# A change to a kernel

A Trainium2 kernel in raw Bass. Each change is traced through the code before it is run; then its result is given, and at the end why.

## The inputs

From the reference program:

~~~python
D_MODEL = 1024
BATCH = 1
SEQ = 1024
DEPTH = 1
DEC_BATCH = 1
DEC_SEQ = 64
PAST_LEN = 1024
CHUNK = 64
HEAD_DIM = 64
N_HEADS = (D_MODEL // 2) // HEAD_DIM
ATT_DIM = N_HEADS * HEAD_DIM
CONV_DIM = D_MODEL // 2
CONV_W = 3
MIX_DIM = ATT_DIM + CONV_DIM
IN_DIM = 4 * ATT_DIM + N_HEADS + 4 * CONV_DIM
SPLIT_POINTS = (ATT_DIM, 2 * ATT_DIM, 3 * ATT_DIM, 4 * ATT_DIM, 4 * ATT_DIM + N_HEADS,
                4 * ATT_DIM + N_HEADS + CONV_DIM, 4 * ATT_DIM + N_HEADS + 2 * CONV_DIM,
                4 * ATT_DIM + N_HEADS + 3 * CONV_DIM)
Q_BLOCK = 128
ATTN_SCALE = HEAD_DIM ** -0.5
EPS = 1e-6
NEG = -1e30
kernel_name = "fox_shortconv_parallel_hybrid_step"
_drawn_inputs = setup_inputs
def setup_inputs(seed: int = 0) -> dict:
    key = jax.random.key(seed)
    ks = jax.random.split(key, 16)
    f32 = jnp.float32
    x_prompt = jax.random.normal(ks[0], (BATCH, SEQ, D_MODEL), f32)
    x_sample = jax.random.normal(ks[1], (DEC_BATCH, DEC_SEQ, D_MODEL), f32)
    cache_k = jax.random.normal(ks[2], (DEPTH, DEC_BATCH, PAST_LEN, N_HEADS, HEAD_DIM), f32)
    cache_v = jax.random.normal(ks[3], (DEPTH, DEC_BATCH, PAST_LEN, N_HEADS, HEAD_DIM), f32)
    cache_logf = jax.nn.log_sigmoid(3.0 + jax.random.normal(ks[4], (DEPTH, DEC_BATCH, PAST_LEN, N_HEADS), f32))
    state_conv = 0.5 * jax.random.normal(ks[5], (DEPTH, DEC_BATCH, CONV_W - 1, CONV_DIM), f32)
    norm_g = 1.0 + 0.01 * jax.random.normal(ks[6], (DEPTH, D_MODEL), f32)
    w_in = jax.random.normal(ks[7], (DEPTH, D_MODEL, IN_DIM), f32) * D_MODEL ** -0.5
    b_f = jax.random.uniform(ks[8], (DEPTH, N_HEADS), f32, minval=1.0, maxval=6.0)
    q_norm_g = 1.0 + 0.01 * jax.random.normal(ks[9], (DEPTH, HEAD_DIM), f32)
    k_norm_g = 1.0 + 0.01 * jax.random.normal(ks[10], (DEPTH, HEAD_DIM), f32)
    conv_w = jax.random.normal(ks[11], (DEPTH, CONV_W, CONV_DIM), f32) * CONV_W ** -0.5
    att_out_g = 1.0 + 0.01 * jax.random.normal(ks[12], (DEPTH, ATT_DIM), f32)
    conv_out_g = 1.0 + 0.01 * jax.random.normal(ks[13], (DEPTH, CONV_DIM), f32)
    w_out = jax.random.normal(ks[14], (DEPTH, MIX_DIM, D_MODEL), f32) * (0.5 * MIX_DIM ** -0.5)
    return {"x_prompt": x_prompt, "x_sample": x_sample, "cache_k": cache_k, "cache_v": cache_v,
            "cache_logf": cache_logf, "state_conv": state_conv, "norm_g": norm_g, "w_in": w_in,
            "b_f": b_f, "q_norm_g": q_norm_g, "k_norm_g": k_norm_g, "conv_w": conv_w,
            "att_out_g": att_out_g, "conv_out_g": conv_out_g, "w_out": w_out}
def setup_inputs(seed=0):
    import zlib
    import numpy as np
    out = dict(_drawn_inputs(seed))
    spreads = {}
    factors = {'cache_logf': 27.115,
     'state_conv': 9.285,
     'norm_g': 3.817,
     'q_norm_g': 8.0,
     'k_norm_g': 5.107,
     'att_out_g': 64.0,
     'conv_out_g': 64.0}
    for name, (base, spread) in spreads.items():
        noise = np.random.default_rng([zlib.crc32(name.encode()), seed]).standard_normal(out[name].shape)
        drawn = base * np.exp(spread * noise) if base else spread * noise
        out[name] = __import__('jax').numpy.asarray(drawn.astype(out[name].dtype))
    for name, factor in factors.items():
        out[name] = (out[name] * factor).astype(out[name].dtype)
    return out
~~~

## The kernel

This version passes the check below. Parts that the changes do not touch are left out, as marked.

~~~python
from contextlib import ExitStack
import concourse.bass as bass
from concourse import mybir
ALU = mybir.AluOpType
ACT = mybir.ActivationFunctionType
AX = mybir.AxisListType.X
F32 = mybir.dt.float32
F32R = mybir.dt.float32r
BF16 = mybir.dt.bfloat16
P = 128
DM = 1024
KD = DM // P
NH = 8
HD = 64
AD = NH * HD
CD = 512
CJ = CD // P
SEQ = 1024
NS = 64
PAST = 1024
TOK = SEQ + NS
NT = 9
PB = SEQ // P
NB = 2 * PB + 1
NEW = PB
EPS = 1e-6
CUTS = [(0, 384), (384, 384), (768, 320)]
COL_F = 4 * AD
COL_B, COL_C, COL_H, COL_G = (COL_F + NH + i * CD for i in range(4))
def rows(i):
    return P if i < PB else NS
def build(nc, x_prompt, x_sample, cache_k, cache_v, cache_logf, state_conv, norm_g, w_in, b_f,
          q_norm_g, k_norm_g, conv_w, att_out_g, conv_out_g, w_out, eye, future, upto,
# ... lines 34 to 36 left out
    with ctx:
        at = [16512]
        def keep(name, shape, dt):
            size = 2 if dt == BF16 else 4
            for n in shape[1:]:
                size *= n
            t = nc.alloc_sbuf_tensor_at(name, shape, dt, offset=at[0])
            at[0] += (size + 31) // 32 * 32
            return t
        ident = keep("ident", [P, P], F32)
        ident_r = keep("ident_r", [P, P], F32R)
# ... lines 48 to 75 left out
        total = keep("total", [P, NB, NH], F32)
        before = keep("before", [P, NB, NH], F32)
        neg_c = keep("neg_c", [P, NB, NH], F32)
        neg_c2 = keep("neg_c2", [P, NB, NH, 2], F32R)
# ... lines 80 to 93 left out
        stage = at[0]
        def place(first):
            spot = [first]
            def put(name, shape, dt):
                size = 4
                for n in shape[1:]:
                    size *= n
                t = nc.alloc_sbuf_tensor_at(name, shape, dt, offset=spot[0])
                spot[0] += (size + 31) // 32 * 32
                assert spot[0] <= 229368, (name, spot[0])
                return t
            return put, spot
        put, spot = place(early)
        xt = put("xt", [P, 2, DM], F32)
# ... lines 108 to 149 left out
        ps = ctx.enter_context(nc.psum_tensor("ps", [P, 8, 512], F32))
        ps_r = ps[:, :, :].bitcast(F32R)
        KQ_FIRST = (6, 0, 1, 2, 3, 4, 5)
        def kq_bank(h, g):
            return 6 if h else KQ_FIRST[g % len(KQ_FIRST)]
        def bank_kq(h, g):
            return ps[:, kq_bank(h, g), :].rearrange("p (b n) -> p b n", n=P)
        all_scores = ps[:, 0:4, :].rearrange("p b n -> p (b n)")
        STEPS = NT * NH
        CHUNKS = 5
        GROUPS = 13
        T_GROUPS = [[list(range(b, min(b + 4, i + 1))) for b in range(0, i + 1, 4)] for i in range(PB)] + [
            [list(range(8)), [8]]]
        T_BEFORE = [sum(len(g) for g in T_GROUPS[:i]) for i in range(NT)]
        T_HEAD = sum(len(g) for g in T_GROUPS)
        assert T_HEAD % 2 == 0 and 4 * GROUPS == 2 * (NB + NT)
        def item_shape(i):
            return (P, (i + 1) * P) if i < PB else (NS, PAST + NS)
        def scores(i):
            return all_scores[:, (i % 2) * 1024:] if i < PB else all_scores[:, 512:]
        def t_src(i, g):
            n = T_BEFORE[i] + g
            nb = len(T_GROUPS[i][g])
            if i < PB:
                return ps[:, 4 + n % 2, 0:nb * P].rearrange("p (b q) -> p b q", q=P)
            return ps[:, 4 + n % 2, :] if g == 0 else ps[0:NS, 4 + n % 2, 0:NS]
        def t_dst(i, g):
            t, b = pT[:, (i // 2) % 2, :], T_GROUPS[i][g]
            if i < PB:
                q0 = (i % 2) * P
                return t.rearrange("p (b q) -> p b q", q=256)[:, b[0]:b[-1] + 1, q0:q0 + P]
            return t[:, 0:8 * NS] if g == 0 else t[0:NS, 8 * NS:9 * NS]
        def takes_at(s):
            h, i = divmod(s, NT)
            if i == 0:
                return [(h - 1, 4)] if h else []
            return [(h, i // 2 - 1)] if i % 2 == 0 and s < STEPS else []
        def puts_at(s):
            h, i = divmod(s, NT)
            if i == 0:
                return [(h - 1, 3)] if h else []
            if s >= STEPS:
                return []
            return [(h, i // 2 - 1)] if i % 2 and i > 1 else [(h - 1, 4)] if i == 1 and h else []
        def kq_at(i):
            return [g for g in (2 * i - 2, 2 * i - 1) if 0 <= g < GROUPS]
        sems = {}
        def sem(name):
            if name not in sems:
                sems[name] = ctx.enter_context(nc.semaphore(name))
            return sems[name]
        s_const, s_first, s_wfl, s_ga, s_vpad, s_lastu2 = (sem(n) for n in "s_const s_first s_wfl s_ga s_vpad s_lastu2".split())
        s_x = [sem("s_x0"), sem("s_x1")]
        s_w = [sem(f"s_w{k}") for k in range(KD)]
        s_wf = sem("s_wf")
        s_cast = sem("s_cast")
        s_xsq, s_xrms, s_hn, s_hT, s_hhi, s_hlo = (sem(n) for n in "s_xsq s_xrms s_hn s_hT s_hhi s_hlo".split())
        s_whi, s_wlo, s_wlo_v, s_wused = sem("s_whi"), sem("s_wlo"), sem("s_wlo_v"), sem("s_wused")
        s_pn, s_ev, s_ss, s_rt, s_norm = (sem(n) for n in "s_pn s_ev s_ss s_rt s_norm".split())
        s_kst, s_vst = [sem("s_kst0"), sem("s_kst1")], [sem("s_vst0"), sem("s_vst1")]
        s_dv = sem("s_dv")
        s_ac = sem("s_ac")
        x_all = [x_prompt[0, i * P:(i + 1) * P, :] for i in range(PB)] + [x_sample[0]]
        k_dst = [k_prompt[0, 0, i * P:(i + 1) * P].rearrange("t h d -> t (h d)") for i in range(PB)] + [
            k_sample[0, 0].rearrange("t h d -> t (h d)")]
        v_dst = [v_prompt[0, 0, i * P:(i + 1) * P].rearrange("t h d -> t (h d)") for i in range(PB)] + [
            v_sample[0, 0].rearrange("t h d -> t (h d)")]
        y_dst = [y_prompt[0, i * P:(i + 1) * P, :] for i in range(PB)] + [y_sample[0]]
        w_rows = w_in[0].rearrange("(k p) n -> p k n", p=P)
        wo_rows = w_out[0].rearrange("(k p) n -> p k n", p=P)
        units = [("a", j, 3 * AD + j * P) for j in range(CJ)]
        for j in range(CJ):
            units += [("C", j, COL_C + j * P), ("h", j, COL_H + j * P), ("B", j, COL_B + j * P), ("g", j, COL_G + j * P)]
        UN = len(units)
        def unit_w(t, u):
            return t[:, (u % 2) * 1024:(u % 2 + 1) * 1024].rearrange("p (k n) -> p k n", k=KD)
        def low_made(c, k):
            if c == 0:
                return (s_wlo_v if k % 2 else s_wlo), k // 2 + 1
            return s_wlo, KD // 2 + (c - 1) * KD + k + 1
        block = ctx.enter_context(nc.Block())
        s_uw = [sem("s_uw0"), sem("s_uw1")]
# ... lines 232 to 236 left out
        s_khi, s_klo, s_ccol = (sem(n) for n in "s_khi s_klo s_ccol".split())
        s_pt, s_evA, s_evV = sem("s_pt"), sem("s_evA"), sem("s_evV")
        s_S, s_max, s_exp, s_T, s_Tcp = (sem(n) for n in "s_S s_max s_exp s_T s_Tcp".split())
        s_O, s_Ocp, s_Ot, s_att, s_rden = (sem(n) for n in "s_O s_Ocp s_Ot s_att s_rden".split())
# ... lines 241 to 247 left out
        WORDER = [4, 5, 6, 7, 0, 1, 2, 3]
        NCONST = 9
        @block.sync
        def _(sp):
            def load_x(i):
                if i >= 2:
                    sp.wait_ge(s_hn, i - 1)
                sp.dma_start(xt[0:rows(i), i % 2, :], x_all[i]).then_inc(s_x[i % 2], 16)
            def load_w(c, k):
                if c:
                    sp.wait_ge(*low_made(c - 1, k))
                sp.dma_start(w_raw[:, k * 512:(k + 1) * 512], w_rows[:, k, c * 512:(c + 1) * 512]).then_inc(s_w[k], 16)
# ... lines 260 to 303 left out
            for h in range(NH):
# ... lines 305 to 307 left out
                if h == 0:
                    sp.wait_ge(s_upe, 3 * UN)
                    sp.wait_ge(s_zss, CJ)
                elif h >= 2:
                    sp.wait_ge(s_O, CHUNKS * (h - 1))
                v = v_raw[:, h % 2]
# ... lines 314 to 316 left out
            def load_wo(n, k):
                b = WORDER[k]
                if n:
                    sp.wait_ge(s_wlo4, k + 1)
                elif k == 0:
                    sp.wait_ge(s_att, CHUNKS * NH)
                sp.dma_start(w_raw[:, k * 512:(k + 1) * 512], wo_rows[:, b, n * 512:(n + 1) * 512]).then_inc(s_wo[k], 16)
            def load_res(e):
                n, i = divmod(e, NT)
                if e >= 2:
                    sp.wait_ge(s_y1, e - 1)
                sp.dma_start(x_res[0:rows(i), e % 2, :], x_all[i][:, n * 512:(n + 1) * 512]).then_inc(s_xr[e % 2], 16)
            def store_y(e):
                n, i = divmod(e, NT)
                sp.wait_ge(s_y2, e + 1)
                sp.dma_start(y_dst[i][:, n * 512:(n + 1) * 512], y_out[0:rows(i), e % 2, :]).then_inc(s_yst[e % 2], 16)
# ... lines 333 to 349 left out
        def _(act):
            def square_x(i):
                r = rows(i)
                act.wait_ge(s_x[i % 2], 16 * (i // 2 + 1))
                act.activation(ps[0:r, 4:6, :].rearrange("p b n -> p (b n)"), xt[0:r, i % 2, :], ACT.Square,
                               accum_out=x_ss[0:r, i:i + 1]).then_inc(s_xsq, 1)
                act.wait_ge(s_xsq, i + 1)
                act.activation(x_rms[0:r, i:i + 1], x_ss[0:r, i:i + 1], ACT.Sqrt, scale=1.0 / DM,
                               bias=eps_c[0:r, :]).then_inc(s_xrms, 1)
            def w_high(c, k):
                act.wait_ge(s_w[k], 16 * (c + 1))
                if c:
                    if k < KD - 1:
                        act.wait_ge(s_wused, (c - 1) * (KD - 1) + k + 1)
                    else:
                        act.wait_ge(s_pn, c * NT)
                act.copy(w_hi[:, k * 512:(k + 1) * 512], w_raw[:, k * 512:(k + 1) * 512]).then_inc(s_whi, 1)
            def h_high(i):
                r = rows(i)
                act.wait_ge(s_hT, i + 1)
                act.copy(h_hi[:, :, i * P:i * P + r],
                         ps[:, 2 * (i % 2):2 * (i % 2) + 2, :].rearrange("p b (k t) -> p (b k) t", t=P)[:, :, 0:r]
                         ).then_inc(s_hhi, 1)
            def evict(c, i):
# ... lines 374 to 376 left out
                if c == 2:
                    if i >= 2:
                        act.wait_ge(s_vst[i % 2], 16 * (i // 2))
                    act.copy(v_out[0:r, i % 2, :], src).then_inc(s_ev, 1)
                    return
                if e >= 2:
                    act.wait_ge(s_ss, e - 1)
                act.copy((qn if c == 0 else kn)[0:r, i, :], src)
                act.activation(sq[0:r, e % 2, :], src, ACT.Square).then_inc(s_ev, 1)
            def root(e):
                r = rows(e % NT)
                act.wait_ge(s_ss, e + 1)
                act.activation(qk_rms[0:r, e, :], qk_ss[0:r, e, :], ACT.Sqrt, scale=1.0 / HD,
                               bias=eps_c[0:r, :]).then_inc(s_rt, 1)
# ... lines 391 to 427 left out
            def unit_high(u):
                act.wait_ge(s_uw[u % 2], 16 * (u // 2 + 1))
                act.wait_ge(s_pn, 3 * NT)
                if u >= 2:
                    act.wait_ge(s_upe, 3 * (u - 1))
                act.copy(unit_w(w_hi, u), unit_w(w_raw, u)).then_inc(s_uhi, 1)
# ... lines 434 to 442 left out
            for u, (kind, j, _) in enumerate(units):
                bank = 3 * (u % 2)
                if kind == "C":
                    if j:
                        act.wait_ge(s_zg, j)
                    for n, (t0, w) in enumerate(CUTS):
                        act.wait_ge(s_upe, 3 * u + n + 1)
                        act.copy(c_sb[:, t0:t0 + w], ps[:, bank + n, 0:w]).then_inc(s_uC, 1)
                if kind in "ag":
                    if kind == "g" and j:
                        act.wait_ge(s_zg, j)
                    if kind == "a" and j == 0:
                        act.wait_ge(s_ev, 3 * NT)
                        act.wait_ge(s_vst[0], 16 * 5)
                        act.wait_ge(s_vst[1], 16 * 4)
                        act.wait_ge(s_norm, 2 * NT)
                        act.wait_ge(s_fn, 1)
                    for n, (t0, w) in enumerate(CUTS):
                        act.wait_ge(s_upe, 3 * u + n + 1)
                        dst = silu_a[:, j, t0:t0 + w] if kind == "a" else g_cv[:, t0:t0 + w]
                        act.activation(dst, ps[:, bank + n, 0:w], ACT.Silu).then_inc(s_uA if kind == "a" else s_uG, 1)
                if kind == "B":
                    act.wait_ge(s_zv, 4 * (j + 1))
                    if j:
                        act.wait_ge(s_zss, j)
                    act.activation(z_sq[:, :], z_cv[:, :], ACT.Square).then_inc(s_zsq, 1)
                if u + 2 < UN:
                    unit_high(u + 2)
            def split_high(h):
                if h:
                    act.wait_ge(s_pt, GROUPS * h)
                else:
                    act.wait_ge(s_upe, 3 * UN)
                cols = slice(h * HD, (h + 1) * HD)
                act.copy(k_sp[:, 0:NT, 1, :], kn[:, :, cols]).then_inc(s_khi, 1)
                act.wait_ge(s_kr, 16 * (h + 1))
                act.copy(k_sp[:, NT:NB, 1, :], k_raw[:, :, :]).then_inc(s_khi, 1)
                act.copy(q_sp[:, :, 0:2, :], qn[:, :, cols].unsqueeze(2).to_broadcast([P, NT, 2, HD])).then_inc(s_khi, 1)
            def spread(h, g):
                if g % 2 == 0:
                    act.wait_ge(s_pt, GROUPS * h + g + 1)
                    if g == 0 and h >= 2:
                        act.wait_ge(s_S, NT * (h - 1))
                    act.copy(kqT[:, h % 2, 4 * g:4 * g + 4, :], bank_kq(h, g)).then_inc(s_evA, 1)
            def soft(h, i):
                act.wait_ge(s_max, NT * h + i + 1)
                if h or i >= 2:
                    act.wait_ge(s_T, T_HEAD * h + T_BEFORE[i - 1] if i else T_HEAD * (h - 1) + T_BEFORE[NT - 1])
                r, nk = item_shape(i)
                n = (NT * h + i) % 2
                act.activation(prob[0:r, n, 0:nk], scores(i)[0:r, 0:nk], ACT.Exp,
                               bias=neg_max[0:r, n:n + 1], accum_out=den[0:r, h % 2, i:i + 1]).then_inc(s_exp, 1)
            def o_take(h, c):
                w = 2 * P if c < 4 else NS
                act.wait_ge(s_O, CHUNKS * h + c + 1)
                if h or c:
                    act.wait_ge(s_Ot, CHUNKS * h + c)
                act.copy(o_sum[:, 0:w], ps[0:HD, 7, 0:w]).then_inc(s_Ocp, 1)
            split_high(0)
            for g in range(GROUPS):
                spread(0, g)
            act.wait_ge(s_zg, CJ)
            act.wait_ge(s_zss, CJ)
            soft(0, 0)
            split_high(1)
            for s in range(STEPS + 1):
                h, i = divmod(s, NT)
                if s < STEPS and h + 1 < NH:
                    for g in kq_at(i):
                        spread(h + 1, g)
                if s + 1 < STEPS:
                    soft(*divmod(s + 1, NT))
                for c_h, c in takes_at(s):
                    o_take(c_h, c)
                if s < STEPS and i == 7 and h + 2 < NH:
                    split_high(h + 2)
            act.wait_ge(s_att, CHUNKS * NH)
            def z_high(i):
                r = rows(i)
                act.copy(h_hi[:, CJ:KD, i * P:i * P + r], zg[:, :, i * P:i * P + r]).then_inc(s_zhi, 1)
            def wo_high(n, k):
                act.wait_ge(s_wo[k], 16 * (n + 1))
                if n and k < KD - 1:
                    act.wait_ge(s_wo_used, k + 1)
                elif n:
                    act.wait_ge(s_y, NT)
                act.copy(w_hi[:, k * 512:(k + 1) * 512], w_raw[:, k * 512:(k + 1) * 512]).then_inc(s_whi4, 1)
            def mix_high(i):
                r = rows(i)
                act.wait_ge(s_mf, i + 1)
                act.copy(h_hi[:, 0:CJ, i * P:i * P + r],
                         mix_f[:, i % 2, :].rearrange("p (j t) -> p j t", j=CJ)[:, :, 0:r]).then_inc(s_mhi, 1)
            z_high(0)
            for k in range(4):
                wo_high(0, k)
            mix_high(0)
            for k in range(4, KD):
                wo_high(0, k)
            act.wait_ge(s_zsum, 1)
            act.activation(z_rms[:, 0:PB], ps[:, 0, 0:2 * PB:2], ACT.Sqrt, scale=1.0 / CD, bias=eps_c[:, :]).then_inc(s_zrms, 1)
            act.activation(z_rms[0:NS, PB:NT], ps[0:NS, 0, 2 * PB:2 * PB + 1], ACT.Sqrt, scale=1.0 / CD,
                           bias=eps_c[0:NS, :]).then_inc(s_zrms, 1)
            for i in range(NT):
                r = rows(i)
                act.activation(a_sq[0:r, :], qn[0:r, i, :], ACT.Square, accum_out=a_ss[0:r, i:i + 1]).then_inc(s_asq, 1)
                act.wait_ge(s_asq, i + 1)
# ... lines 549 to 567 left out
            def split_low(h):
                cols = slice(h * HD, (h + 1) * HD)
                pool.wait_ge(s_khi, 3 * h + 1)
                pool.tensor_tensor(k_sp[:, 0:NT, 0, :], kn[:, :, cols], k_sp[:, 0:NT, 1, :].bitcast(F32), ALU.subtract).then_inc(s_klo, 1)
                pool.wait_ge(s_khi, 3 * h + 2)
                pool.tensor_tensor(k_sp[:, NT:NB, 0, :], k_raw[:, :, :], k_sp[:, NT:NB, 1, :].bitcast(F32), ALU.subtract).then_inc(s_klo, 1)
                pool.wait_ge(s_khi, 3 * h + 3)
                pool.tensor_tensor(q_sp[:, :, 2, :], qn[:, :, cols], q_sp[:, :, 0, :].bitcast(F32), ALU.subtract).then_inc(s_klo, 1)
# ... lines 576 to 583 left out
        def _(dve):
            done = [0]
            def link(ins):
                done[0] += 1
                ins.then_inc(s_dv, 1)
                dve.wait_ge(s_dv, done[0])
# ... lines 590 to 594 left out
            def normalise(i):
                r = rows(i)
                dve.wait_ge(s_xrms, i + 1)
                link(dve.reciprocal(x_inv[0:r, i:i + 1], x_rms[0:r, i:i + 1]))
                if i >= 2:
                    dve.wait_ge(s_hT, i - 1)
                dve.scalar_tensor_tensor(out=hn[0:r, i % 2, :], in0=xt[0:r, i % 2, :], scalar=x_inv[0:r, i:i + 1],
                                         in1=g_x[0:r, :], op0=ALU.mult, op1=ALU.mult).then_inc(s_hn, 1)
            def h_low(i):
                r = rows(i)
                dve.wait_ge(s_hhi, i + 1)
                cols = slice(i * P, i * P + r)
                dve.tensor_tensor(h_lo[:, :, cols],
                                  ps[:, 2 * (i % 2):2 * (i % 2) + 2, :].rearrange("p b (k t) -> p (b k) t", t=P)[:, :, 0:r],
                                  h_hi[:, :, cols].bitcast(F32), ALU.subtract).then_inc(s_hlo, 1)
            def sums(e):
                r = rows(e % NT)
                dve.wait_ge(s_ev, e + 1)
                dve.tensor_reduce(qk_ss[0:r, e, :], sq[0:r, e % 2, :].rearrange("p (h d) -> p h d", h=NH), AX,
                                  ALU.add).then_inc(s_ss, 1)
            def norm(e):
                c, i = divmod(e, NT)
                r = rows(i)
                t, g = (qn, g_q) if c == 0 else (kn, g_k)
                v = t[0:r, i, :].rearrange("p (h d) -> p h d", h=NH)
                dve.wait_ge(s_rt, e + 1)
                link(dve.reciprocal(qk_inv[0:r, e, :], qk_rms[0:r, e, :]))
                if c == 0:
                    link(dve.tensor_scalar(qk_inv[0:r, e, :], qk_inv[0:r, e, :], HD ** -0.5, None, ALU.mult))
                link(dve.tensor_tensor(v, v, qk_inv[0:r, e, :].unsqueeze(2).to_broadcast([r, NH, HD]), ALU.mult))
                dve.tensor_tensor(v, v, g[0:r, :].unsqueeze(1).to_broadcast([r, NH, HD]), ALU.mult).then_inc(s_norm, 1)
            dve.wait_ge(s_first, 32)
            def w_low(k):
                b = slice(k * 512, (k + 1) * 512)
                dve.wait_ge(s_whi, k + 1)
                dve.tensor_tensor(w_lo[:, b], w_raw[:, b], w_hi[:, b].bitcast(F32), ALU.subtract).then_inc(s_wlo_v, 1)
# ... lines 631 to 675 left out
            link(dve.tensor_copy(total[:, :, :], ps[:, 6, NB * NH:2 * NB * NH].rearrange("p (b h) -> p b h", h=NH)))
            dve.memset(before[:, 0, :], 0.0).then_inc(s_dv, 1)
            done[0] += 1
            link(dve.memset(before[:, NEW + 1, :], 0.0))
            for b in range(1, PB):
                dve.tensor_tensor(before[:, b, :], before[:, b - 1, :], total[:, b - 1, :], ALU.add).then_inc(s_dv, 1)
                done[0] += 1
                link(dve.tensor_tensor(before[:, NEW + 1 + b, :], before[:, NEW + b, :], total[:, NEW + b, :], ALU.add))
            link(dve.tensor_tensor(before[:, NEW, :], before[:, NB - 1, :], total[:, NB - 1, :], ALU.add))
            link(dve.scalar_tensor_tensor(out=neg_c[:, :, :], in0=ps[:, 6, 0:NB * NH].rearrange("p (b h) -> p b h", h=NH),
                                          scalar=-1.0, in1=before[:, :, :], op0=ALU.mult, op1=ALU.subtract))
            link(dve.tensor_copy(neg_c2[:, :, :, 0], neg_c[:, :, :]))
            dve.tensor_tensor(neg_c2[:, :, :, 1], neg_c[:, :, :], neg_c2[:, :, :, 0].bitcast(F32), ALU.subtract).then_inc(s_negc, 1)
# ... lines 689 to 691 left out
            def c_cols(h):
                if h:
                    dve.wait_ge(s_pt, GROUPS * h)
                else:
                    dve.wait_ge(s_pad, 3)
                    dve.wait_ge(s_negc, 1)
                dve.tensor_copy(k_sp[:, :, 2, 0:2], neg_c2[:, :, h, :].bitcast(F32)).then_inc(s_ccol, 1)
            link(dve.memset(u_cv[:, 0:2], 0.0))
            for u, (kind, j, _) in enumerate(units):
                bank = 3 * (u % 2)
                if kind == "h":
# ... lines 703 to 718 left out
                    W = TOK + 2
                    dve.tensor_copy(last_u[:, j, 0:2], u_cv[:, SEQ:SEQ + 2]).then_inc(s_lastu2, 1)
                    dve.tensor_copy(last_u[:, j, 2:4], u_cv[:, TOK + 2:TOK + 4]).then_inc(s_lastu2, 1)
                    link(dve.tensor_scalar(y_cv[:, :], u_cv[:, 0:W], taps[:, j, 0:1], None, ALU.mult))
                    link(dve.scalar_tensor_tensor(out=y_cv[:, :], in0=u_cv[:, 1:W + 1], scalar=taps[:, j, 1:2],
                                                  in1=y_cv[:, :], op0=ALU.mult, op1=ALU.add))
                    dve.scalar_tensor_tensor(out=y_cv[:, :], in0=u_cv[:, 2:W + 2], scalar=taps[:, j, 2:3],
                                             in1=y_cv[:, :], op0=ALU.mult, op1=ALU.add).then_inc(s_lastu, 1)
                if kind == "B":
                    dve.wait_ge(s_lastu, j + 1)
                    if j:
                        dve.wait_ge(s_zsq, j)
                        dve.wait_ge(s_zg, j)
                    for n, (t0, w) in enumerate(CUTS):
                        dve.wait_ge(s_upe, 3 * u + n + 1)
                        m = min(w, SEQ - t0)
                        ins = dve.tensor_tensor(z_cv[:, t0:t0 + m], ps[:, bank + n, 0:m], y_cv[:, t0:t0 + m], ALU.mult)
                        if m < w:
                            ins.then_inc(s_zv, 1)
                            ins = dve.tensor_tensor(z_cv[:, SEQ:TOK], ps[:, bank + n, m:w], y_cv[:, SEQ + 2:TOK + 2], ALU.mult)
                        ins.then_inc(s_zv, 1)
                if u == UN - 1:
                    dve.wait_ge(s_upe, 3 * UN)
                    dve.memset(k_sp[:, :, 2, :].bitcast(F32), 0.0).then_inc(s_pad, 1)
                    dve.memset(q_sp[:, :, 3, 2:HD].bitcast(F32), 0.0).then_inc(s_pad, 1)
                    dve.memset(q_sp[:, :, 3, 0:2].bitcast(F32), 1.0).then_inc(s_pad, 1)
                    c_cols(0)
                if kind == "g":
                    dve.wait_ge(s_uG, 3 * (j + 1))
                    dve.wait_ge(s_zv, 4 * (j + 1))
                    dve.scalar_tensor_tensor(out=zg[:, j, :], in0=z_cv[:, :], scalar=g_conv[:, j:j + 1], in1=g_cv[:, :],
                                             op0=ALU.mult, op1=ALU.mult).then_inc(s_zg, 1)
                    dve.wait_ge(s_zsq, j + 1)
                    if j == 0:
                        dve.tensor_copy(z_ss[:, :], z_sq[:, :]).then_inc(s_zss, 1)
                    else:
                        dve.wait_ge(s_zss, j)
                        dve.tensor_tensor(z_ss[:, :], z_ss[:, :], z_sq[:, :], ALU.add).then_inc(s_zss, 1)
            def spread(h, g):
                if g % 2:
                    dve.wait_ge(s_pt, GROUPS * h + g + 1)
                    if g == 1 and h >= 2:
                        dve.wait_ge(s_S, NT * (h - 1))
                    dve.tensor_copy(kqT[:, h % 2, 4 * g:4 * g + 4, :], bank_kq(h, g)).then_inc(s_evV, 1)
            def top(h, i):
                dve.wait_ge(s_S, NT * h + i + 1)
                if h or i >= 2:
                    dve.wait_ge(s_exp, NT * h + i - 1)
                r, nk = item_shape(i)
                n = (NT * h + i) % 2
                dve.tensor_reduce(neg_max[0:r, n:n + 1], scores(i)[0:r, 0:nk], AX, ALU.max, negate=True).then_inc(s_max, 1)
            def t_part(h, i):
                c = i // 2
                for g in range(len(T_GROUPS[i])):
                    dve.wait_ge(s_T, T_HEAD * h + T_BEFORE[i] + g + 1)
                    if i % 2 == 0 and g == 0 and c >= 2:
                        dve.wait_ge(s_O, CHUNKS * h + c - 1)
                    elif i == 0 and g == 0 and h:
                        dve.wait_ge(s_O, CHUNKS * h)
                    dve.tensor_copy(t_dst(i, g), t_src(i, g)).then_inc(s_Tcp, 1)
            def o_put(h, c):
                i0, i1 = (2 * c, 2 * c + 2) if c < 4 else (PB, NT)
                m, n = rows(i0), i1 - i0
                r = rden[0:m, h % 2, i0:i1]
                dve.wait_ge(s_exp, NT * h + i1)
                dve.reciprocal(r, den[0:m, h % 2, i0:i1]).then_inc(s_rden, 1)
                dve.wait_ge(s_rden, CHUNKS * h + c + 1)
                dve.wait_ge(s_Ot, CHUNKS * h + c + 1)
                dve.tensor_tensor(qn[0:m, i0:i1, h * HD:(h + 1) * HD],
                                  ps[0:m, 7, 256:256 + n * HD].rearrange("p (i d) -> p i d", i=n),
                                  r.unsqueeze(2).to_broadcast([m, n, HD]), ALU.mult).then_inc(s_att, 1)
            for g in range(GROUPS):
                spread(0, g)
            top(0, 0)
            c_cols(1)
            for s in range(STEPS + 1):
                h, i = divmod(s, NT)
                for g in kq_at(i - 1) if s < STEPS and h + 1 < NH and i else ():
                    spread(h + 1, g)
                if s + 1 < STEPS:
                    top(*divmod(s + 1, NT))
                for c_h, c in puts_at(s):
                    o_put(c_h, c)
                if s < STEPS:
                    t_part(h, i)
                if s < STEPS and i == 7 and h + 2 < NH:
                    c_cols(h + 2)
            o_put(NH - 1, 4)
            def z_low(i):
                cols = slice(i * P, i * P + rows(i))
                dve.wait_ge(s_zhi, i + 1)
                dve.tensor_tensor(h_lo[:, CJ:KD, cols], zg[:, :, cols], h_hi[:, CJ:KD, cols].bitcast(F32), ALU.subtract).then_inc(s_zlo, 1)
            def mix(i):
                r = rows(i)
                cols = slice(i * P, i * P + r)
                m = mix_f[:, i % 2, :].rearrange("p (j t) -> p j t", j=CJ)[:, :, 0:r]
                dve.wait_ge(s_mT, i + 1)
                dve.tensor_tensor(m, ps[:, i % 2, :].rearrange("p (j t) -> p j t", j=CJ)[:, :, 0:r], silu_a[:, :, cols],
                                  ALU.mult).then_inc(s_mf, 1)
            def mix_low(i):
                r = rows(i)
                cols = slice(i * P, i * P + r)
                m = mix_f[:, i % 2, :].rearrange("p (j t) -> p j t", j=CJ)[:, :, 0:r]
                dve.wait_ge(s_mhi, i + 1)
                dve.tensor_tensor(h_lo[:, 0:CJ, cols], m, h_hi[:, 0:CJ, cols].bitcast(F32), ALU.subtract).then_inc(s_mlo, 1)
            def result(e):
                n, i = divmod(e, NT)
                r = rows(i)
                bank = 2 + 2 * (e % 3)
                if n == 0:
                    dve.wait_ge(s_arms, i + 1)
                    dve.reciprocal(a_inv[0:r, i:i + 1], a_rms[0:r, i:i + 1]).then_inc(s_inv, 1)
                    dve.wait_ge(s_inv, 3 + i)
                dve.wait_ge(s_y, e + 1)
                dve.wait_ge(s_xr[e % 2], 16 * (e // 2 + 1))
                if e:
                    dve.wait_ge(s_y2, e)
                dve.scalar_tensor_tensor(out=y_part[0:r, :], in0=ps[0:r, bank, :], scalar=z_inv[0:r, i:i + 1],
                                         in1=x_res[0:r, e % 2, :], op0=ALU.mult, op1=ALU.add).then_inc(s_y1, 1)
                dve.wait_ge(s_y1, e + 1)
# ... lines 839 to 856 left out
        def _(pe):
            def three(out, a_hi, a_lo, b_hi, b_lo, first, last):
                pe.matmul(out, a_hi, b_hi, start=first, stop=False)
                pe.matmul(out, a_hi, b_lo, start=False, stop=False)
                return pe.matmul(out, a_lo, b_hi, start=False, stop=last)
            def turn_x(i):
                r = rows(i)
                pe.wait_ge(s_hn, i + 1)
                if i >= 2:
                    pe.wait_ge(s_hlo, i - 1)
                for k in range(KD):
                    t = pe.transpose(ps[:, 2 * (i % 2) + k // 4, (k % 4) * P:(k % 4) * P + r],
                                     hn[0:r, i % 2, k * P:(k + 1) * P], ident[0:r, 0:r])
                t.then_inc(s_hT, 1)
            def project(c, i):
# ... lines 872 to 877 left out
                for k in range(KD):
# ... lines 879 to 881 left out
                    m = three(ps[0:r, 6 + e % 2, :], h_hi[:, k, cols], h_lo[:, k, cols], w_hi[:, w], w_lo[:, w], k == 0, k == KD - 1)
                    if e == 0 and k == 4:
                        turn_x(1)
                    if i == NT - 1 and k < KD - 1:
                        m.then_inc(s_wused, 1)
                m.then_inc(s_pn, 1)
            pe.wait_ge(s_first, 32)
            turn_x(0)
            for c in range(3):
                for i in range(NT):
                    if c == 0 and i + 1 < NT and i:
                        turn_x(i + 1)
                    project(c, i)
# ... lines 895 to 907 left out
            def cumulate():
                pe.wait_ge(s_lf, 1)
                pe.wait_ge(s_clf, 16)
                pe.matmul(ps[:, 6, 0:NB * NH], upto_f[:, :], lf[:, :, :], start=True, stop=True).then_inc(s_cum, 1)
                pe.matmul(ps[:, 6, NB * NH:2 * NB * NH], ones_f[:, :], lf[:, :, :], start=True, stop=True).then_inc(s_cum, 1)
            for u, (kind, j, _) in enumerate(units):
                bank = 3 * (u % 2)
                if u == 0:
                    pe.wait_ge(s_fsb, 3)
                if u >= 2:
                    k2, j2, _ = units[u - 2]
                    if k2 == "a":
                        pe.wait_ge(s_uA, 3 * (j2 + 1))
                    elif k2 == "C":
                        pe.wait_ge(s_uC, 3 * (j2 + 1))
                    elif k2 == "h":
                        pe.wait_ge(s_uH, 5 * (j2 + 1))
                    elif k2 == "B":
                        pe.wait_ge(s_zv, 4 * (j2 + 1))
                    else:
                        pe.wait_ge(s_uG, 3 * (j2 + 1))
                pe.wait_ge(s_ulo, u + 1)
                wh, wl = unit_w(w_hi, u), unit_w(w_lo, u)
                for n, (t0, w) in enumerate(CUTS):
                    for k in range(KD):
                        m = three(ps[:, bank + n, 0:w], wh[:, k, :], wl[:, k, :], h_hi[:, k, t0:t0 + w], h_lo[:, k, t0:t0 + w],
                                  k == 0, k == KD - 1)
                    m.then_inc(s_upe, 1)
                if u == 1:
                    cumulate()
            def kq_group(h, g):
                if g == 0:
                    pe.wait_ge(s_klo, 3 * h + 1)
                    pe.wait_ge(s_ccol, h + 1)
                elif g == NT * 2 // 4:
                    pe.wait_ge(s_klo, 3 * h + 2)
                elif g == NB * 2 // 4:
                    pe.wait_ge(s_klo, 3 * h + 3)
                last = g - len(KQ_FIRST)
                if h == 0:
                    if last >= 0:
                        pe.wait_ge(s_evV if last % 2 else s_evA, last // 2 + 1)
                elif g == 0:
                    pe.wait_ge(s_evA, 7 * h)
                elif g % 2:
                    pe.wait_ge(s_evA, 7 * h + (g + 1) // 2)
                else:
                    pe.wait_ge(s_evV, 6 * h + g // 2)
                for n in range(4):
                    b, part = divmod(4 * g + n, 2)
                    if b < NB:
                        src = k_sp[:, b, part:part + 2, :]
                    else:
                        src = q_sp[:, b - NB, 2 * part:2 * part + 2, :]
                    t = pe.transpose(ps_r[:, kq_bank(h, g), n * P:(n + 1) * P], src.rearrange("p s d -> p (s d)"), ident_r[:, :])
                t.then_inc(s_pt, 1)
            def score(h, i):
                if i == 0:
                    pe.wait_ge(s_evA, 7 * (h + 1))
                    pe.wait_ge(s_evV, 6 * (h + 1))
                if i == 0 and h:
                    pe.wait_ge(s_exp, NT * h - 2)
                elif i == 1 and h:
                    pe.wait_ge(s_exp, NT * h)
                elif i >= 2:
                    pe.wait_ge(s_exp, NT * h + (i if i == 8 else i - 1))
                m = rows(i)
                out = scores(i)
                if i < PB:
                    pieces = [(b, min(b + 4, i + 1), b * P) for b in range(0, i + 1, 4)]
                else:
                    pieces = [(NT, NT + 4, 0), (NT + 4, NB, 512), (NEW, NEW + 1, PAST)]
                par = kqT[:, h % 2].rearrange("p (b s) n -> p b s n", s=2)
                for b0, b1, col in pieces:
                    width = P if b0 != NEW or i < PB else NS
                    own = b1 == i + 1 if i < PB else b0 == NEW
                    n = (b1 - b0) * width
                    for part in range(2):
                        ins = pe.matmul(out[0:m, col:col + n], par[:, NB + i, part, 0:m], par[:, b0:b1, part, 0:width],
                                        start=part == 0, stop=part == 1 and not own)
                    if own:
                        ins = pe.matmul(out[0:m, col + n - width:col + n], ident_b[0:m, 0:m], future_b[0:m, 0:width],
                                        start=False, stop=True)
                ins.then_inc(s_S, 1)
            def turn_p(h, i):
                pe.wait_ge(s_exp, NT * h + i + 1)
                m = rows(i)
                for g, blocks in enumerate(T_GROUPS[i]):
                    n = T_BEFORE[i] + g
                    if h or n >= 2:
                        pe.wait_ge(s_Tcp, T_HEAD * h + n - 1)
                    for b in blocks:
                        w = P if b < 8 else NS
                        t = pe.transpose(ps[0:w, 4 + n % 2, (b - blocks[0]) * m:(b - blocks[0] + 1) * m],
                                         prob[0:m, (NT * h + i) % 2, b * P:b * P + w], ident[0:m, 0:m])
                    t.then_inc(s_T, 1)
            def weigh(h, c):
                if c == 0:
                    pe.wait_ge(s_vr[h % 2], 48 * (h // 2 + 1))
                if h or c:
                    pe.wait_ge(s_att, CHUNKS * h + c)
                pe.wait_ge(s_Tcp, T_HEAD * h + (T_BEFORE[2 * c + 2] if c < 4 else T_HEAD))
                t, v = pT[:, c % 2, :], v_raw[:, h % 2]
                if c < 4:
                    for b in range(2 * c + 2):
                        q0 = 0 if b <= 2 * c else P
                        ins = pe.matmul(ps[0:HD, 7, q0:256], v[:, b, :], t[:, b * 256 + q0:(b + 1) * 256], start=b == 0,
                                        stop=b == 2 * c + 1, skip_group_check=True)
                else:
                    for n in range(9):
                        k = P if n < 8 else NS
                        b = NT + n if n < 8 else NEW
                        ins = pe.matmul(ps[0:HD, 7, 0:NS], v[0:k, b, :], t[0:k, n * NS:(n + 1) * NS], start=n == 0,
                                        stop=n == 8, skip_group_check=True)
                ins.then_inc(s_O, 1)
            def o_turn(h, c):
                pe.wait_ge(s_Ocp, CHUNKS * h + c + 1)
                if h or c:
                    pe.wait_ge(s_att, CHUNKS * h + c)
                for n in range(2 if c < 4 else 1):
                    m = P if c < 4 else NS
                    t = pe.transpose(ps[0:m, 7, 256 + n * HD:256 + (n + 1) * HD], o_sum[:, n * P:n * P + m], ident[0:HD, 0:HD])
                t.then_inc(s_Ot, 1)
            for g in range(GROUPS):
                kq_group(0, g)
            score(0, 0)
            for s in range(STEPS + 1):
                h, i = divmod(s, NT)
                ahead = kq_at(i) if s < STEPS and h + 1 < NH else []
                if s + 1 < STEPS:
                    score(*divmod(s + 1, NT))
                for g in ahead[0:1]:
                    kq_group(h + 1, g)
                for c_h, c in puts_at(s):
                    o_turn(c_h, c)
                if s < STEPS:
                    turn_p(h, i)
                for c_h, c in takes_at(s):
                    weigh(c_h, c)
                for g in ahead[1:]:
                    kq_group(h + 1, g)
            o_turn(NH - 1, 4)
            def turn_mix(i):
                r = rows(i)
                if i == 0:
                    pe.wait_ge(s_att, CHUNKS * NH)
                if i >= 2:
                    pe.wait_ge(s_mf, i - 1)
                if i == 2:
                    pe.wait_ge(s_zrms, 2)
                for j in range(CJ):
                    t = pe.transpose(ps[:, i % 2, j * P:j * P + r], qn[0:r, i, j * P:(j + 1) * P], ident[0:r, 0:r])
                t.then_inc(s_mT, 1)
            turn_mix(0)
            pe.wait_ge(s_mf, 1)
            for i in range(NT):
                r = rows(i)
                m = pe.matmul(ps[0:r, 0, 2 * i:2 * i + 2], z_ss[:, i * P:i * P + r], ones_f[:, 0:2], start=True, stop=True)
            m.then_inc(s_zsum, 1)
            for e in range(2 * NT):
                n, i = divmod(e, NT)
                r = rows(i)
                bank = 2 + 2 * (e % 3)
                cols = slice(i * P, i * P + r)
                if n == 0 and i + 1 < NT:
                    turn_mix(i + 1)
                if e >= 3:
                    pe.wait_ge(s_y2, e - 2)
                for k in range(KD):
                    if i == 0:
                        pe.wait_ge(s_wlo4, n * KD + k + 1)
                    if n == 0 and k == 0:
                        pe.wait_ge(s_zlo, i + 1)
                    if n == 0 and k == 4:
                        pe.wait_ge(s_mlo, i + 1)
                    w = slice(k * 512, (k + 1) * 512)
                    m = three(ps[0:r, bank + k // 4, :], h_hi[:, WORDER[k], cols], h_lo[:, WORDER[k], cols], w_hi[:, w], w_lo[:, w],
                              k % 4 == 0, k % 4 == 3)
                    if n == 0 and i == NT - 1 and k < KD - 1:
                        m.then_inc(s_wo_used, 1)
                    if k == KD - 1:
                        m.then_inc(s_y, 1)
    return nc
_OUTS = [("y_prompt", (1, SEQ, DM)), ("y_sample", (1, NS, DM)), ("k_prompt", (1, 1, SEQ, NH, HD)),
         ("v_prompt", (1, 1, SEQ, NH, HD)), ("logf_prompt", (1, 1, SEQ, NH)), ("k_sample", (1, 1, NS, NH, HD)),
         ("v_sample", (1, 1, NS, NH, HD)), ("logf_sample", (1, 1, NS, NH)), ("conv_last", (P, CJ, 4))]
def kernel(**inputs):
# ... lines 1095 to 1097 left out
    def by_channel(a):
        return np.ascontiguousarray(a.reshape(-1, CJ, P).transpose(2, 1, 0))
    a = {n: np.asarray(v) for n, v in inputs.items()}
    for n in ("state_conv", "conv_w"):
# ... lines 1102 to 1107 left out
    a["upto"] = (q[:, None] <= q[None, :]).astype(np.float32)
    nc = bacc.Bacc("TRN2", target_bir_lowering=False, num_devices=1)
    arrays, args = {}, {}
    for n, v in a.items():
        v = np.ascontiguousarray(v)
        arrays[f"in_{n}"] = v
        args[n] = nc.dram_tensor(f"in_{n}", v.shape, F32, kind="ExternalInput").ap()
    for n, shape in _OUTS:
        args[n] = nc.dram_tensor(f"out_{n}", shape, F32, kind="ExternalOutput").ap()
    build(nc, **args)
    r = run_bass_kernel_spmd(nc, [arrays], core_ids=[0]).results[0]
    last = np.asarray(r["out_conv_last"]).transpose(2, 1, 0).reshape(4, CD)
    return (r["out_y_prompt"], r["out_y_sample"], r["out_k_prompt"], r["out_v_prompt"], r["out_logf_prompt"],
            last[0:2].reshape(1, 1, 2, CD), r["out_k_sample"], r["out_v_sample"], r["out_logf_sample"],
            last[2:4].reshape(1, 1, 2, CD))
~~~

## The check

Each version is built for the chip and then run in the instruction-level simulator with its race detector on. The run must end, and the outputs must be finite and agree with the reference within bounds. A version can fail by a data race, a semaphore race, a deadlock, NaN or inf, wrong values, a read of memory that it has not written, or a refusal by the build. The simulator fills memory that was never written with NaN and refuses most reads of bytes that still belong to an earlier tile.

## Change 1, to the kernel above

~~~diff
--- before.py
+++ after.py
@@ -192,7 +192,16 @@
                 return []
             return [(h, i // 2 - 1)] if i % 2 and i > 1 else [(h - 1, 4)] if i == 1 and h else []
         def kq_at(i):
-            return [g for g in (2 * i - 2, 2 * i - 1) if 0 <= g < GROUPS]
+            return KQ_STEPS[i]
+        KQ_STEPS = [[0, 1], [2], [3, 4], [5], [6, 7], [8], [9, 10], [11, 12], []]
+        KQ_SECOND = [groups[1] for groups in KQ_STEPS if len(groups) > 1]
+        KQ_LATE = (0, 7)
+        def by_dve(h, g):
+            return g in KQ_SECOND if h else g % 2 == 1
+        def kq_read(h, g):
+            before = [(h2, g2) for h2 in range(h + 1) for g2 in range(GROUPS if h2 < h else g + 1)]
+            mine = by_dve(h, g)
+            return (s_evV if mine else s_evA), sum(by_dve(*b) == mine for b in before)
         sems = {}
         def sem(name):
             if name not in sems:
@@ -479,9 +488,9 @@
                 act.copy(k_sp[:, NT:NB, 1, :], k_raw[:, :, :]).then_inc(s_khi, 1)
                 act.copy(q_sp[:, :, 0:2, :], qn[:, :, cols].unsqueeze(2).to_broadcast([P, NT, 2, HD])).then_inc(s_khi, 1)
             def spread(h, g):
-                if g % 2 == 0:
+                if not by_dve(h, g):
                     act.wait_ge(s_pt, GROUPS * h + g + 1)
-                    if g == 0 and h >= 2:
+                    if g < 3 and h >= 2:
                         act.wait_ge(s_S, NT * (h - 1))
                     act.copy(kqT[:, h % 2, 4 * g:4 * g + 4, :], bank_kq(h, g)).then_inc(s_evA, 1)
             def soft(h, i):
@@ -507,9 +516,9 @@
             split_high(1)
             for s in range(STEPS + 1):
                 h, i = divmod(s, NT)
-                if s < STEPS and h + 1 < NH:
-                    for g in kq_at(i):
-                        spread(h + 1, g)
+                ahead = kq_at(i) if s < STEPS and h + 1 < NH else []
+                for g in ahead:
+                    spread(h + 1, g)
                 if s + 1 < STEPS:
                     soft(*divmod(s + 1, NT))
                 for c_h, c in takes_at(s):
@@ -755,9 +764,9 @@
                         dve.wait_ge(s_zss, j)
                         dve.tensor_tensor(z_ss[:, :], z_ss[:, :], z_sq[:, :], ALU.add).then_inc(s_zss, 1)
             def spread(h, g):
-                if g % 2:
+                if by_dve(h, g):
                     dve.wait_ge(s_pt, GROUPS * h + g + 1)
-                    if g == 1 and h >= 2:
+                    if g < 3 and h >= 2:
                         dve.wait_ge(s_S, NT * (h - 1))
                     dve.tensor_copy(kqT[:, h % 2, 4 * g:4 * g + 4, :], bank_kq(h, g)).then_inc(s_evV, 1)
             def top(h, i):
@@ -793,13 +802,16 @@
             c_cols(1)
             for s in range(STEPS + 1):
                 h, i = divmod(s, NT)
-                for g in kq_at(i - 1) if s < STEPS and h + 1 < NH and i else ():
-                    spread(h + 1, g)
+                ahead = kq_at(i) if s < STEPS and h + 1 < NH else []
                 if s + 1 < STEPS:
                     top(*divmod(s + 1, NT))
                 for c_h, c in puts_at(s):
                     o_put(c_h, c)
-                if s < STEPS:
+                if s < STEPS and i in KQ_LATE:
+                    t_part(h, i)
+                for g in ahead:
+                    spread(h + 1, g)
+                if s < STEPS and i not in KQ_LATE:
                     t_part(h, i)
                 if s < STEPS and i == 7 and h + 2 < NH:
                     c_cols(h + 2)
@@ -943,16 +955,11 @@
                     pe.wait_ge(s_klo, 3 * h + 2)
                 elif g == NB * 2 // 4:
                     pe.wait_ge(s_klo, 3 * h + 3)
-                last = g - len(KQ_FIRST)
                 if h == 0:
-                    if last >= 0:
-                        pe.wait_ge(s_evV if last % 2 else s_evA, last // 2 + 1)
-                elif g == 0:
-                    pe.wait_ge(s_evA, 7 * h)
-                elif g % 2:
-                    pe.wait_ge(s_evA, 7 * h + (g + 1) // 2)
+                    if g >= len(KQ_FIRST):
+                        pe.wait_ge(*kq_read(0, g - len(KQ_FIRST)))
                 else:
-                    pe.wait_ge(s_evV, 6 * h + g // 2)
+                    pe.wait_ge(*(kq_read(h, g - 1) if g else kq_read(h - 1, GROUPS - 1)))
                 for n in range(4):
                     b, part = divmod(4 * g + n, 2)
                     if b < NB:
@@ -963,8 +970,8 @@
                 t.then_inc(s_pt, 1)
             def score(h, i):
                 if i == 0:
-                    pe.wait_ge(s_evA, 7 * (h + 1))
-                    pe.wait_ge(s_evV, 6 * (h + 1))
+                    for mine in (False, True):
+                        pe.wait_ge(*kq_read(h, max(g for g in range(GROUPS) if by_dve(h, g) == mine)))
                 if i == 0 and h:
                     pe.wait_ge(s_exp, NT * h - 2)
                 elif i == 1 and h:
@@ -1040,12 +1047,14 @@
                     kq_group(h + 1, g)
                 for c_h, c in puts_at(s):
                     o_turn(c_h, c)
-                if s < STEPS:
+                if s < STEPS and i in KQ_LATE:
                     turn_p(h, i)
                 for c_h, c in takes_at(s):
                     weigh(c_h, c)
                 for g in ahead[1:]:
                     kq_group(h + 1, g)
+                if s < STEPS and i not in KQ_LATE:
+                    turn_p(h, i)
             o_turn(NH - 1, 4)
             def turn_mix(i):
                 r = rows(i)
~~~

### Trace

1. The diff in order.
 - `kq_at` now reads `KQ_STEPS` (9 entries). `by_dve` and `kq_read` are new and give the owner and count of each kq group on s_evA and s_evV.
 - ACT `spread`: the owner test is `not by_dve`, and the s_S wait covers g < 3. It touches kqT and, in heads after 0, bank 6.
 - ACT loop: same place in the step, new group list.
 - DVE `spread`: owner test and s_S wait likewise.
 - DVE loop: the spread moves from the start of the next step to the same step, placed around `t_part` (pT, banks 4 and 5).
 - PE `kq_group`: the bank-reuse waits are rebuilt from `kq_read`.
 - PE `score`: the head-start waits on s_evA and s_evV are rebuilt.
 - PE loop: `turn_p` moves last in a step, except for i in (0, 7).

2. Names and coverage. `KQ_STEPS` is bound after `def kq_at` but before any call, so the closure resolves. Its groups flatten to 0..12, each once and ascending. Steps 0, 2, 4, 6 and 7 have two groups, so `KQ_SECOND` = [1, 4, 7, 10, 12]. Head 0 gives DVE 6 groups and ACT 7; each later head gives DVE 5 and ACT 8. Group 12 covers slots 48..51, and 2*(NB+NT) = 52, so the last slice fits.

3. Do the counts name the right copy? `kq_read(0,12)` is (s_evA, 7). `kq_read(1,0)` is (s_evA, 8), `kq_read(1,1)` is (s_evV, 7), and `kq_read(1,12)` is (s_evV, 11). Only ACT increments s_evA and only DVE increments s_evV. Each goes through its groups in ascending order, and the Trainium skill's PSUM page states these two queues are strict FIFO. A count therefore identifies one copy.

4. Can PE overwrite a bank still being read? In head 0, group g >= 7 reuses the bank of g-7 and waits for `kq_read(0, g-7)`: g=7 waits s_evA 1, g=8 waits s_evV 1, g=12 (reusing group 5) waits s_evV 3. In later heads all groups use bank 6, and each waits for the copy of the preceding group. Group (1,0)'s bank-reuse wait is only s_evA 7, yet the last head-0 user of bank 6 is group 7, read by DVE. `score(0,0)` stands earlier on PE and waits s_evA 7 and s_evV 6, so that read is over. Group (2,0) waits s_evV 11, which is group (1,12). ACT and DVE never hold bank 6 together, because the second reader waits s_pt for a group that PE writes only after the first read.

5. Does `score(h,0)` see the whole of kqT? For h=0 the maxima are 12 (ACT) and 11 (DVE), counts 7 and 6. For h=1 they are 11 (ACT) and 12 (DVE), counts 15 and 11. Every group of the head is under one of the two.

6. Can an early spread hit kqT still in use? `spread(h+1, 0)` now runs at i=0. Its half was read by head h-1. The first ACT group is 0 and the first DVE group is 1; both satisfy g < 3 and wait s_S >= 9*h, which is `score(h-1,8)`. Groups after them follow on the same queues. Head 1 has no such wait, but its half has had no earlier score. ACT has passed s_zg and s_zss before the loop, and DVE is past its unit code. The addresses are in left-out lines; those guards stand ahead of both old and new positions.

7. Are the k_sp and q_sp sources ready one step earlier? `split_high(h+2)` and `c_cols(h+2)` run at (h,7), before (h+1,0). `kq_group` retains its s_klo waits at g = 0, 4, 8 and its s_ccol wait. Group 4 is the first with b=9, group 8 the first with q, so those boundaries hold. Overwriting the splits needs s_pt >= 13*(h+2), meaning group (h+1,12), which PE issues in step 7 and whose own wait is ACT's group 11.

8. Step i=0, h >= 1, as a possible cycle.
 - PE: score(h,1), kq(h+1,0), o_turn(h-1,3), turn_p(h,0), weigh(h-1,4), kq(h+1,1).
 - ACT: spread 0, soft(h,1), o_take(h-1,4).
 - DVE: top(h,1), o_put(h-1,3), t_part(h,0), spread 1.
 `score(h,1)` waits s_exp 9h, made in ACT's step (h-1,7). `o_turn` needs o_take(h-1,3), from the previous ACT step. `weigh` needs s_att 5(h-1)+4, which DVE gives before t_part, and s_Tcp 14h, from the previous t_part. `t_part(h,0)` waits s_O 5h, which that weigh supplies without needing t_part(h,0). kq 1 waits ACT's group 0, the first thing ACT does. No cycle.

9. Step i=2. PE: score(h,3), kq 3, weigh(h,0), kq 4, turn_p(h,2). kq 3 waits ACT's group 2 from step 1. weigh waits s_Tcp 14h+2, from DVE's step 1. kq 4 waits ACT's group 3. DVE: top(h,3), spread 4, t_part(h,2); spread 4 needs kq 4, which precedes turn_p on PE, and t_part then meets turn_p. ACT's soft(h,3) waits s_T 14h+2, from turn_p(h,1) in step 1. The delayed turn_p is not demanded within its own step by soft. o_take(h,0) needs only the weigh. Steps 4 and 6 repeat this; two-part items such as turn_p(h,6) (n = 8, 9) wait s_Tcp 14h+7 and 14h+8, supplied through t_part(h,5).

10. Odd steps. At i=1 kq 2 waits DVE's group 1, done at the end of DVE's step 0. Then o_turn(h-1,4) needs the step-0 o_take, and turn_p(h,1) comes last, needing soft(h,1). At i=3 kq 5 waits DVE's group 4; o_turn(h,0) precedes turn_p(h,3). DVE's o_put waits only for o_turn.

11. Steps 7 and 8. PE: score(h,8) waits s_exp 9h+8 (soft in ACT's step 6), then kq 11 waits DVE's 10, o_turn(h,2), turn_p(h,7), kq 12. DVE: top, o_put, t_part(h,7), spread 12, c_cols, the matching order. At step 8, score(h+1,0) needs ACT's 11 and DVE's 12, both reached in step 7. weigh(h,3) needs s_Tcp 14h+12 from t_part(h,7), and turn_p(h,8) follows. The next soft(h+1,1) waits s_T 14(h+1), after that turn_p.

12. Could the weigh/turn_p swap expose pT, prob or bank 7? pT writes still wait s_O: i=4 waits 5h+1, i=6 waits 5h+2, i=8 waits 5h+3. prob reuse waits s_T for two items back. Banks 4 and 5 wait s_Tcp, and bank 7 is guarded by s_att, s_Ocp and s_Ot with weigh and o_turn in unchanged relative order.

13. The end. For h=7 `ahead` is empty on all three engines. At s=72, h is 8, and `s < STEPS` guards turn_p and t_part on both branches; o_turn(7,3) and weigh(7,4) still run. Shapes and dtypes of both copies are unchanged, and both engines may read PSUM and write SBUF, as the Trainium skill's PSUM page lists.

14. Weighing. No printed place leaves an unordered access or a circular wait. The riskiest new access is the write of bank 6 by `kq_group(h, g)` while its reader now alternates irregularly; `pe.wait_ge(*(kq_read(h, g - 1) if g else kq_read(h - 1, GROUPS - 1)))` closes it, with `score(0,0)` covering the first use after head 0. The forecast is a pass, with residual risk in left-out memory placement and the left-out k_raw load wait.

Verdict before the run: it passes the check (chance of passing: 94 in 100).

### Result

The version passed the check.

## Why change 1 passed

A near version deadlocked:

~~~text
DeadlockException: Deadlock detected!
simulate(): machine quiescent with 22 timeline(s) still parked — deadlock:
  core 0 I-1583: parked on SemWait { wait: SyncWait { sync_type: semaphore, id: 167, ant_name: Some("s_khi"), wait_mode: sem_ge_imm, wait_value: Some(7), wait_reg: None }, receive_overhead_ns: 35 }
  core 0 I-2199: parked on SemWait { wait: SyncWait { sync_type: semaphore, id: 170, ant_name: Some("s_pt"), wait_mode: sem_ge_imm, wait_value: Some(26), wait_reg: None }, receive_overhead_ns: 7 }
[cut]
~~~

From that version to this one:

~~~diff
--- before.py
+++ after.py
@@ -193,7 +193,8 @@
             return [(h, i // 2 - 1)] if i % 2 and i > 1 else [(h - 1, 4)] if i == 1 and h else []
         def kq_at(i):
-            first = 3 * (i // 2) + 2 * (i % 2)
-            return [g for g in ([first] if i % 2 else [first, first + 1]) if g < GROUPS]
-        KQ_SECOND = [kq_at(i)[1] for i in range(0, NT, 2) if len(kq_at(i)) > 1]
+            return KQ_STEPS[i]
+        KQ_STEPS = [[0, 1], [2], [3, 4], [5], [6, 7], [8], [9, 10], [11, 12], []]
+        KQ_SECOND = [groups[1] for groups in KQ_STEPS if len(groups) > 1]
+        KQ_LATE = (0, 7)
         def by_dve(h, g):
             return g in KQ_SECOND if h else g % 2 == 1
@@ -807,9 +808,9 @@
                 for c_h, c in puts_at(s):
                     o_put(c_h, c)
-                if s < STEPS and i == 0:
+                if s < STEPS and i in KQ_LATE:
                     t_part(h, i)
                 for g in ahead:
                     spread(h + 1, g)
-                if s < STEPS and i:
+                if s < STEPS and i not in KQ_LATE:
                     t_part(h, i)
                 if s < STEPS and i == 7 and h + 2 < NH:
@@ -1047,5 +1048,5 @@
                 for c_h, c in puts_at(s):
                     o_turn(c_h, c)
-                if s < STEPS and i == 0:
+                if s < STEPS and i in KQ_LATE:
                     turn_p(h, i)
                 for c_h, c in takes_at(s):
@@ -1053,5 +1054,5 @@
                 for g in ahead[1:]:
                     kq_group(h + 1, g)
-                if s < STEPS and i:
+                if s < STEPS and i not in KQ_LATE:
                     turn_p(h, i)
             o_turn(NH - 1, 4)
~~~

The tightest place is the end of each head. `split_high(h + 2)` and `c_cols(h + 2)` run at `i == 7` and wait for `s_pt` at `GROUPS` times (h + 2). That is the transpose of group (h+1, 12), so PE must issue group 12 without needing anything after those calls.

`KQ_STEPS` puts `[11, 12]` at step 7 and `[]` at step 8. PE issues group 12 in step 7, after the copy of group 11. It therefore also precedes `score(h+1, 0)` in step 8, which waits for the copies of groups 11 and 12.

The near version's formula gives `[11]` at i=7 and `[12]` at i=8. With h=0, `s_pt` stops at 13 + 12 = 25. The printed wait for 26 fits `split_high(2)` and `c_cols(2)` alike; the message does not name the engine. The printed `s_khi` wait for 7 is `split_low(2)`, 3·2+1, fed by `split_high(2)`.

PE is likely parked in `score(1, 0)`, on `s_evA` 7+9 = 16. It stands ahead of `kq_group(1, 12)` in step 8, which by itself already closes a cycle.

The rule comes from the code: an in-order stream must not wait for something it, or an engine it blocks, produces only later.

The trace in hindsight. The forecast was right. Step 7 decided it: it placed group (h+1,12) in PE's step 7, before the `s_pt` waits; step 11 added that `score(h+1,0)` finds both copies reached.

Step 9 says "o_take(h,0) needs only the weigh"; for h above 0 it also waits for `s_Ot` at 5h. Step 10 says "DVE's o_put waits only for o_turn"; it also waits for `s_exp` at 9h+i1 and for `s_rden`. All of these are produced in time, so the conclusions stand.

Step 14 ranked bank 6 as riskiest, while the near run broke on the group 12 placement. Steps 6 and 14 left memory placement and the `k_raw` load to left-out lines; the simulator pass settles both for this check, not for a chip.

To carry over. When a software-pipelined schedule is redistributed over steps, check that the last group is issued before every wait on the full group count and before the next head's first use, on each in-order engine.
